# A change to a kernel

A Trainium2 kernel in Tile for eight cores. Each change is traced through the code before it is run; then its result is given, and at the end why.

## The inputs

From the reference program:

~~~python
D_MODEL = 1024
BATCH = 1
SEQ = 1024
DEPTH = 1
CTX_LEN = 256
GRID_W = 64
RG_WIDTH = D_MODEL
RG_HEADS = 8
RG_HEAD_DIM = RG_WIDTH // RG_HEADS
RG_C = 8.0
CONV_WIDTH = 4
CONV_PAD_LO = 1
S5_WIDTH = D_MODEL
S5_GROUP = 16
S5_GROUPS = S5_WIDTH // S5_GROUP
S5_STATE = 64
DT_MIN = 1e-3
DT_MAX = 1e-1
MIX_WIDTH = RG_WIDTH + S5_WIDTH
IN_WIDTH = 2 * RG_WIDTH + S5_WIDTH
D_FF = 4 * D_MODEL
N_MOD = 6
DEEPNORM_ALPHA = (2.0 * DEPTH) ** 0.25
DEEPNORM_BETA = (8.0 * DEPTH) ** -0.25
LN_EPS = 1e-5
kernel_name = 'hybrid_rglru_s5_deepnorm_prefix_dit'
~~~

## The kernel

This version passes the check below. Parts that the changes do not touch are left out, as marked.

~~~python
import math
import numpy as np
import ml_dtypes
from concourse import mybir
import concourse.bass as bass
from concourse.libnrt import PhysicalAddress, logical_to_physical_core_id, get_dma_mask_from_physical
BF = mybir.dt.bfloat16
F32 = mybir.dt.float32
ACT = mybir.ActivationFunctionType
ALU = mybir.AluOpType
DEP = mybir.DependencyInfo(mybir.DependencyClass.Sync, mybir.DependencyReason.DATA)
ORD = mybir.DependencyInfo(mybir.DependencyClass.NoSync, mybir.DependencyReason.DATA)
G8 = [list(range(8))]
ALPHA = 2.0 ** 0.25
EPS = 1e-5
MAGIC = 1.5 * 2.0 ** 23
TWO_PI = 2.0 * math.pi
SIN_SCALE = TWO_PI * (1.0 - 3e-7)
CORES = ("core_a", "core_b", "hbm")
def input_shard_spec():
    s4 = (None, None, CORES, None)
    s5 = (None, None, CORES, None, None)
# ... lines 23 to 44 left out
class Peer:
    def __init__(self, src, dst):
        self.to = dict(pid=dst.pnc, routing_id=dst.rid, dma_engine_mask=get_dma_mask_from_physical(src.phys, dst.phys))
        self.inc = bin(self.to["dma_engine_mask"]).count("1")
def rank_pa(arm, rank):
    phys = logical_to_physical_core_id(arm.logical - arm.logical % 8 + rank, arm.node_id_4)
    return PhysicalAddress.from_phys(phys % 128, node_id=arm.node_id_4)
def constants():
    q = np.arange(8)
    expo = np.zeros((128, 33), np.float32)
    for par in range(2):
        expo[:64, par * 8:par * 8 + 8] = 15 - 2 * q - par
        expo[64:, par * 8:par * 8 + 8] = 2 * q + par
        expo[:64, 16 + par * 8:24 + par * 8] = 2 * q + 1 + par
        expo[64:, 16 + par * 8:24 + par * 8] = 16 - 2 * q - par
    cidx = np.broadcast_to(np.arange(80, dtype=np.float32), (128, 80))
    m16 = (np.arange(128)[:, None] % 16 == np.arange(16)[None, :]).astype(np.float32)
    return np.ascontiguousarray(np.concatenate([expo, cidx, m16], axis=1))
def kernel(tc, ins, outs):
    nc = tc.nc
    V, S, T, P, SP = nc.vector, nc.scalar, nc.tensor, nc.gpsimd, nc.sync
    pid = nc.partition_id()
    class Stream:
        def __init__(self, eng):
            self.eng, self.last, self.bb = eng, None, None
        def behind(self, ins):
            if self.last is not None and self.bb is nc.cur_bb:
                tc.add_manual_dep(ins, self.last.name, ORD, reason="order")
            self.last, self.bb = ins, nc.cur_bb
        def __getattr__(self, name):
            fn = getattr(self.eng, name)
            def call(*a, **k):
                r = fn(*a, **k)
                self.behind(r.ins)
                return r
            return call
    V, S, T, P, SP = (Stream(e) for e in (V, S, T, P, SP))
    def tt(out, a, b, op, eng=V):
        return eng.tensor_tensor(out, a, b, op)
    def ts(out, a, s1, op0, s2=None, op1=None, eng=V):
        if op1 is None:
            return eng.tensor_scalar(out, a, s1, None, op0)
        return eng.tensor_scalar(out, a, s1, s2, op0, op1)
    def after(later, earlier):
        tc.add_manual_dep(later.ins, earlier.ins.name, DEP, reason="pace")
        return later
    with tc.sbuf_pool(name="sb", bufs=1) as pool, tc.psum_pool(name="ps", bufs=8) as psp, \
            tc.tile_pool(name="dr", bufs=1, space=bass.MemoryType.DRAM) as dp:
        glu = pool.tile([128, 8, 1024], BF, name="glu")
        wo = pool.tile([128, 8, 1024], BF, name="wo")
        xtA = pool.tile([128, 8, 64], BF, name="xtA")
        xtB = pool.tile([128, 8, 64], BF, name="xtB")
        gT = pool.tile([128, 8, 128], BF, name="gT")
        rT = pool.tile([128, 8, 128], BF, name="rT")
        front = tc.sbuf_pool(name="front", bufs=1)
        fp = front.__enter__()
        def psum(shape, dt=F32):
            t = psp.tile(shape, dt, tag="ps", name="ps")
            return t
        def r8(ap):
            return ap.rearrange("(k p) -> k p", p=128)
        def ft(shape, name, dt=BF, tag=None):
            return fp.tile(shape, dt, name=name, tag=tag or name)
        vv = ft([128, 2, 8, 16, 16], "vv", tag="C")
        ada1 = ft([128, 8, 256], "ada1", tag="ada")
        pxv = ft([128, 2, 8, 16, 16], "pxv", tag="A")
        tmpa = ft([128, 8, 17, 16], "tmpa", tag="B")
        wsel = ft([128, 8, 240], "wsel", tag="wsel")
        xq = ft([128, 1024], "xq", tag="xq")
        cq = ft([32, 1024], "cq")
        xallA = ft([128, 8, 8, 64], "xallA")
        xallB = ft([128, 8, 8, 64], "xallB")
        xallC = ft([128, 8, 8, 32], "xallC")
        win = ft([128, 8, 3, 128], "win")
        winl = ft([128, 8, 3, 128], "winl")
        m1a = ft([128, 8, 4], "m1a", F32)
        m2a = pool.tile([128, 8, 4], F32, name="m2a")
        c1cm = tc.collective(replica_groups=G8, shared_outs=[t[:] for t in (xallA, xallB, xallC, m1a, rT, gT, m2a)], sems=7)
        c1 = c1cm.__enter__()
        def send(slot, tile, out, in_, **how):
            inc = c1.remote_dma_broadcast_einops(out, in_, remote_sem=c1.sems[slot], **how)
            c1.wait_inc(c1.sems[slot], inc, acquire=[tile[:]])
            P.last, P.bb = c1.last_trigger.ins, nc.cur_bb
            return c1.last_trigger
        def gather(slot, tile, out, in_):
            return send(slot, tile, out, in_, repeat="R p f -> S p R f")
        ident = pool.tile([128, 128], BF, name="ident")
        rowc = ft([16, 128], "rowc")
        rowa = ft([48, 128], "rowa")
        rows = ft([12, 128], "rows")
        prm = ft([8, 3, 2, 64], "prm")
        ldt = ft([8, 2], "ldt")
        cst = ft([128, 129], "cst", F32)
        expo, cidx, m16 = cst[:, 0:33], cst[:, 33:113], cst[:, 113:129]
        bb = ft([128, 2, 8, 16], "bb")
        cc = ft([128, 2, 2, 64], "cc")
        wg = ft([128, 4, 128], "wg")
        ada = ins["ada_w"][0].rearrange("(k p) c -> p k c", p=128)
        wv = ins["w_in"][0].rearrange("(k p) (s c) -> p k s c", p=128, s=3)
        SP.dma_start(out=xq[:], in_=ins["x"][0])
        S.dma_start(out=ident[:], in_=nc.inline_tensor(np.eye(128, dtype=ml_dtypes.bfloat16), name="eye_tab")[:, :])
        S.dma_start(out=rowc[0:8, :], in_=r8(ins["c"][0]))
        S.dma_start(out=rowc[8:16, :], in_=r8(ins["c_ctx"]))
        P.dma_start(out=ldt[:], in_=ins["s5_log_dt"][0].rearrange("d g -> g d"))
        P.dma_start(out=prm[:, 1], in_=ins["s5_a_im"][0].rearrange("d g p -> g d p"))
        P.dma_start(out=prm[:, 0], in_=ins["s5_a_re"][0].rearrange("d g p -> g d p"))
        P.dma_start(out=cst[:], in_=nc.inline_tensor(constants(), name="cst_tab")[:, :])
        S.dma_start(out=cq[:], in_=ins["ctx"][0])
        SP.dma_start(out=ada1[:], in_=ada[:, :, bass.ds(pid * 256, 256)])
        S.dma_start(out=rowa[:], in_=r8(ins["ada_b"][0]))
        SP.dma_start(out=win[:, :, 2, :], in_=wv[:, :, 2, bass.ds(pid * 128, 128)])
        P.dma_start(out=rows[5:7, :], in_=ins["rg_lambda"][0])
        P.dma_start(out=rows[7:9, :], in_=ins["rg_ba"][0])
        P.dma_start(out=rows[9:11, :], in_=ins["rg_bi"][0])
        P.dma_start(out=rows[0:4, :], in_=ins["conv_w"][0])
        P.dma_start(out=rows[4:5, :], in_=ins["conv_b"][:, :])
        P.dma_start(out=rows[11:12, :], in_=ins["s5_d"][:, :])
# ... lines 162 to 166 left out
        bz = ft([128, 2, 1152], "bz")
        rgx = ft([128, 1286], "rgx")
        kt_ = ft([128, 2, 16, 16], "kt_")
        halfpi = ft([128, 1], "halfpi", F32)
        ones = pool.tile([128, 128], BF, name="ones")
        epst = pool.tile([128, 1], F32, name="epst")
        one1 = pool.tile([1, 128], BF, name="one1")
# ... lines 174 to 187 left out
        ptc = psum([128, 16], BF)
        T.transpose(ptc[:], rowc[:], ident[0:16, 0:16])
        vc = ft([128, 16], "vc", F32)
        tnc = ft([128, 16], "tnc", F32)
        S.activation(tnc[:], ptc[:], ACT.Tanh, scale=0.5)
        V.tensor_copy(vc[:], ptc[:])
        S.copy(xtB[:], pxa[:, :, 64:128])
        sil = pool.tile([128, 2, 8], BF, name="sil")
        V.scalar_tensor_tensor(sil[:].rearrange("p a b -> p (a b)"), tnc[:], 1.0, vc[:], ALU.add, ALU.mult)
        V.tensor_copy(wsel[:, :, 112:128], ident[:].rearrange("p (g h) -> p g h", h=16))
        V.tensor_copy(prm[:, 2], ldt[:].unsqueeze(2).to_broadcast([8, 2, 64]))
        pp = psum([128, 3, 8], BF)
        for i in range(3):
            T.transpose(pp[:, i, :], prm[:, i].rearrange("g d p -> g (d p)"), ident[0:8, 0:8])
        pm = psum([128, 2, 2])
        for i in range(2):
            for k in range(8):
                T.matmul(pm[:, i, :], ada1[:, k, i * 128:(i + 1) * 128], sil[:, :, k], start=k == 0, stop=k == 7)
        pv = ft([128, 3, 8], "pv", F32)
        V.tensor_copy(pv[:], pp[:])
        are, aim = pv[:, 0], pv[:, 1]
        small = ft([128, 24, 8], "small", F32)
# ... lines 210 to 214 left out
        ts(Yt, Yt, 1.0 / TWO_PI, ALU.mult)
        ts(t0, Yt, MAGIC, ALU.add, MAGIC, ALU.subtract)
        tt(f1, Yt, t0, ALU.subtract)
        m1 = ft([128, 4], "m1", F32)
        ts(m1[:], pm[:].rearrange("p a b -> p (a b)"), 0.5, ALU.mult)
        gather(1, m1a, m1a[:], m1[:])
        xb_sent = gather(2, xallB, xallB[:].rearrange("p r k t -> p r (k t)"), xtB[:].rearrange("p k t -> p (k t)"))
        pxc = psum([128, 8, 32], BF)
        for k in range(8):
            T.transpose(pxc[:, k, :], cq[:, k * 128:(k + 1) * 128], ident[0:32, 0:32])
        pta = psum([128, 48], BF)
        T.transpose(pta[:], rowa[:], ident[0:48, 0:48])
        ptr_ = psum([128, 12], BF)
        T.transpose(ptr_[:], rows[:], ident[0:12, 0:12])
        pcc = psum([128, 2, 128], BF)
        for i in range(2):
            T.transpose(pcc[:, i, :], cc[:, i].rearrange("q d p -> q (d p)"), ident[:])
        xe = ft([128, 8, 33], "xe", F32)
        fe = ft([128, 8, 33], "fe", F32)
# ... lines 234 to 246 left out
        ab = pool.tile([128, 48], F32, name="ab")
# ... lines 248 to 250 left out
        S.activation(rho, X, ACT.Exp, scale=16.0)
        S.activation(th, X, ACT.Tanh, scale=0.5)
# ... lines 253 to 255 left out
        S.activation(siny, f1, ACT.Sin, scale=SIN_SCALE)
        S.activation(sy, f1, ACT.Sin, scale=SIN_SCALE / 2)
# ... lines 258 to 260 left out
        vec = pool.tile([128, 12], F32, name="vec")
        V.tensor_copy(vec[:], ptr_[:])
        def col(i):
            return vec[:, i:i + 1]
        half = ft([128, 5], "half", F32)
# ... lines 266 to 273 left out
        V.scalar_tensor_tensor(em1, th, 2.0, t0, ALU.mult, ALU.mult)
        m1f = ft([128, 2, 16], "m1f", F32)
        tt(m1f[:].rearrange("p b (r a) -> p r a b", a=2), m1a[:].rearrange("p r (a b) -> p r a b", a=2),
           ab[:, 0:16].rearrange("p (r a) -> p r a", a=2).unsqueeze(3).to_broadcast([128, 8, 2, 2]), ALU.add)
        sc1 = ft([128, 2, 8], "sc1", F32)
        ts(sc1[:], m1f[:, :, 8:16], 1.0, ALU.add)
        xtD = ft([128, 8, 32], "xtD")
        xtE = ft([128, 8, 32], "xtE", F32)
        tt(xtE[:], xtC[:], sc1[:, 1].unsqueeze(2).to_broadcast([128, 8, 32]), ALU.mult)
        tt(xtD[:], xtE[:], m1f[:, 1, 0:8].unsqueeze(2).to_broadcast([128, 8, 32]), ALU.add)
        xc_sent = gather(3, xallC, xallC[:].rearrange("p r k t -> p r (k t)"), xtD[:].rearrange("p k t -> p (k t)"))
        for k in range(8):
            ts(winl[:, k, 2], win[:, k, 2], sc1[:, 0, k:k + 1], ALU.mult)
        shb = ft([128, 8], "shb")
        V.tensor_copy(shb[:], m1f[:, 0, 0:8])
        def xrhs(k, h):
            return (xallA, xallB)[h][:, :, k, :]
        for s in (0, 1):
            after(SP.dma_start(out=win[:, :, s, :], in_=wv[:, :, s, bass.ds(pid * 128, 128)]), xc_sent)
        for d in range(2):
            SP.dma_start(out=wg[:, d], in_=ins["rg_wa"][0, d, 0])
            SP.dma_start(out=wg[:, 2 + d], in_=ins["rg_wi"][0, d, 0])
        pace = []
        def load(out, in_):
            d = SP.dma_start(out=out, in_=in_)
            after(d, pace[-4] if len(pace) >= 4 else xc_sent)
            pace.append(d)
        ada2 = ft([128, 8, 512], "ada2", tag="ada")
        for k in range(0, 8, 2):
            load(ada2[:, k:k + 2], ada[:, k:k + 2, bass.ds(pid * 512 + 2048, 512)])
        rowsb = pool.tile([72, 128], BF, name="rowsb")
        for off, n, cnt in ((0, "s5_glu_b", 8), (8, "b_out", 8), (16, "ln1_g", 8), (24, "ln1_b", 8), (32, "mlp_b2", 8), (40, "mlp_b1", 16)):
            SP.dma_start(out=rowsb[off:off + cnt, :], in_=r8(ins[n][0]))
        gv = ins["s5_glu_w"][0].rearrange("(k p) c -> p k c", p=128)
        wov = ins["w_out"][0].rearrange("(k p) c -> p k c", p=128)
        for k in range(8):
            load(glu[:, k], gv[:, k])
        for k in range(8):
            load(wo[:, k], wov[:, k])
        bias = ft([128, 3], "bias", F32)
        s5u = ft([128, 2, 8, 80], "s5u", tag="s5u")
        pb = psum([128, 3])
        pS = [psum([128, 8, 64]) for _ in range(2)]
        for k in range(8):
            T.matmul(pS[0][:], winl[:, k, 2, :], xrhs(k, 0), start=k == 0, stop=k == 7)
        for k in range(8):
            T.matmul(pb[:, 2:3], win[:, k, 2, :], shb[:, k:k + 1], start=k == 0, stop=k == 7)
        for k in range(8):
            T.matmul(pS[1][:], winl[:, k, 2, :], xrhs(k, 1), start=k == 0, stop=k == 7)
        pSc = psum([128, 256])
        for k in range(8):
            T.matmul(pSc[:], win[:, k, 2, :], xallC[:, :, k, :], start=k == 0, stop=k == 7)
        pw = ft([128, 2, 8, 33], "pw")
        tt(pw[:, 1], xe[:], sne[:], ALU.mult)
        tt(pw[:, 0], xe[:], cse[:], ALU.mult)
        V.tensor_copy(bias[:, 2:3], pb[:, 2:3])
        S.copy(pxv[:, 0], pw[:, 0, :, 0:16].unsqueeze(3).to_broadcast([128, 8, 16, 16]))
        S.activation(s5u[:, 0, :, 16:80], pS[0][:], ACT.Identity, bias=bias[:, 2:3])
        S.copy(pxv[:, 1], pw[:, 1, :, 0:16].unsqueeze(3).to_broadcast([128, 8, 16, 16]))
        tt(t0, sy, sy, ALU.mult)
        ts(cm1, t0, -2.0, ALU.mult)
        V.scalar_tensor_tensor(re, cm1, 1.0, em1, ALU.add, ALU.mult)
        V.scalar_tensor_tensor(im, em1, 1.0, siny, ALU.add, ALU.mult)
# ... lines 337 to 354 left out
        tt(bbar[:, 1], btmp[:, 2], btmp[:, 3], ALU.add)
        ts(nr[:], fr[:], MAGIC, ALU.add, MAGIC, ALU.subtract, eng=P)
        tt(fr[:], fr[:], nr[:], ALU.subtract, eng=P)
        rhoa = ft([128, 8, 80], "rhoa", F32)
        P.tensor_copy(rhoa[:], rho.unsqueeze(2).to_broadcast([128, 8, 80]))
        P.memset(rhoa[:, :, 0:1], 0.0)
        ct = ft([128, 3, 8, 16], "ct")
        S.copy(ct[:, 0].rearrange("p g h -> p (g h)"), pcc[:, 0])
        S.activation(ct[:, 1].rearrange("p g h -> p (g h)"), pcc[:, 1], ACT.Copy, scale=-1.0)
        S.activation(ct[:, 2].rearrange("p g h -> p (g h)"), pcc[:, 0], ACT.Copy, scale=-1.0)
        S.copy(s5u[:, :, :, 0:16], pSc[:].rearrange("p (c q k) -> p k q c", k=2, q=8))
        rots = ft([128, 8, 80], "rots")
        rotc = ft([128, 8, 80], "rotc")
        S.activation(rots[:], fr[:], ACT.Sin, scale=SIN_SCALE)
        S.activation(fr[:], fr[:], ACT.Abs)
        S.activation(rotc[:], fr[:], ACT.Sin, scale=-SIN_SCALE, bias=halfpi[:])
        vt = tmpa[:, :, 0:16]
        def bj(i):
            return bbar[:, i].unsqueeze(2).to_broadcast([128, 8, 16, 16])
        pj = [pxv[:, i] for i in range(2)]
        tt(vv[:, 0], pj[0], bj(0), ALU.mult)
        ts(s5u[:, 1, :, 16:80], pS[1][:], bias[:, 2:3], ALU.add)
        for k in range(8):
            ts(winl[:, k, 0], win[:, k, 0], sc1[:, 0, k:k + 1], ALU.mult)
        tt(vt, pj[1], bj(1), ALU.mult)
        tt(vv[:, 0], vv[:, 0], vt, ALU.subtract)
        tt(vv[:, 1], pj[0], bj(1), ALU.mult)
        tt(vt, pj[1], bj(0), ALU.mult)
        tt(vv[:, 1], vv[:, 1], vt, ALU.add)
        wy = ft([128, 2, 8, 17, 16], "wy")
        tmpc = ft([128, 8, 17, 16], "tmpc")
        def cj(i):
            return ct[:, i].unsqueeze(2).to_broadcast([128, 8, 17, 16])
        tt(wy[:, 1], pw[:, 0, :, 16:33].unsqueeze(3).to_broadcast([128, 8, 17, 16]), cj(1), ALU.mult, eng=P)
        tt(tmpc[:], pw[:, 1, :, 16:33].unsqueeze(3).to_broadcast([128, 8, 17, 16]), cj(2), ALU.mult, eng=P)
        tt(wy[:, 1], wy[:, 1], tmpc[:], ALU.add, eng=P)
        P.tensor_copy(bz[:].rearrange("p i (g x) -> p i g x", x=144)[:, :, :, 0:16], bbar[:])
        u5 = ft([128, 2, 8, 96], "u5")
        def u5part(kt, gq, eng):
            p = psum([128, 4, 80])
            for gi in range(4):
                for q in range(8):
                    T.matmul(p[:, gi], wsel[:, gq * 4 + gi, 112 - 16 * q:240 - 16 * q], s5u[:, kt, q, :], start=q == 0, stop=q == 7)
            (S.copy if eng is S else V.tensor_copy)(u5[:, kt, gq * 4:gq * 4 + 4, 0:80], p[:])
        u5part(0, 0, V)
        u5part(0, 1, V)
        lamn = ft([128, 2], "lamn", F32)
        s2 = ft([128, 2], "s2", F32)
        k4 = ft([128, 2], "k4", F32)
        S.activation(lamn[:], vec[:, 5:7], ACT.Softplus, scale=-1.0)
        gdum = ft([128, 1], "gdum", F32)
        S.activation(gdum[:], lamn[:, 0:1], ACT.Gelu_apprx_tanh)
        px = ft([128, 2, 8, 17, 16], "px", tag="A")
        dcw = ft([128, 4, 128], "dcw")
        for k in range(4):
            ts(dcw[:, k], ident[:], col(k), ALU.mult, 0.5, ALU.mult)
        ts(s2[:], lamn[:], -4.0, ALU.mult)
        ts(k4[:], lamn[:], 2.0, ALU.mult)
        for k in range(8):
            T.matmul(pb[:, 0:1], win[:, k, 0, :], shb[:, k:k + 1], start=k == 0, stop=k == 7)
        V.tensor_copy(bias[:, 0:1], pb[:, 0:1])
        for h in range(2):
            p = psum([128, 8, 64])
            for k in range(8):
                T.matmul(p[:], winl[:, k, 0, :], xrhs(k, h), start=k == 0, stop=k == 7)
            o = rgx[:, 260:1284].rearrange("p (r h w) -> p h r w", h=2, w=64)[:, h]
            if h == 0:
                S.activation(o, p[:], ACT.Identity, bias=bias[:, 0:1])
            else:
                ts(o, p[:], bias[:, 0:1], ALU.add)
        p = psum([128, 256])
        for k in range(8):
            T.matmul(p[:], win[:, k, 0, :], xallC[:, :, k, :], start=k == 0, stop=k == 7)
        S.copy(rgx[:, 1:257], p[:])
        for i in range(2):
            S.copy(px[:, i], pw[:, i, :, 16:33].unsqueeze(3).to_broadcast([128, 8, 17, 16]))
        u5part(1, 0, V)
        u5part(1, 1, V)
        V.tensor_copy(u5[:, :, :, 80:96], u5[:, :, :, 0:16])
        xc = ft([128, 1280], "xc", tag="cq")
        chunks = [(0, 256, 0), (256, 512, 259), (768, 512, 771)]
        for ci, (o, n, b0) in enumerate(chunks):
            p = psum([128, 512])
            for k in range(4):
                T.matmul(p[:, 0:n], dcw[:, k], rgx[:, b0 + k:b0 + k + n], start=k == 0, stop=k == 3)
            if ci == 1:
                ts(xc[:, o:o + n], p[:, 0:n], half[:, 0:1], ALU.add)
            else:
                S.activation(xc[:, o:o + n], p[:, 0:n], ACT.Identity, bias=half[:, 0:1])
        ws = ft([128, 2, 2, 8, 128], "ws", tag="W")
        for i in range(2):
            for kt in range(2):
                pw_ = psum([128, 8, 128], BF)
                for g in range(8):
                    T.transpose(pw_[:, g, :], vv[:, i, g, kt * 8:kt * 8 + 8, :].rearrange("p e h -> p (e h)"), ident[:])
                V.tensor_copy(ws[:, i, kt], pw_[:])
        tr = ft([128, 2, 1280], "tr")
        ti = ft([128, 2, 1280], "ti")
        def gate(w, dst, d):
            for (o, n, b0) in chunks:
                p = psum([128, 512])
                T.matmul(p[:, 0:n], wg[:, w + d], xc[:, o:o + n], start=True, stop=True)
                S.activation(dst[:, d, o:o + n], p[:, 0:n], ACT.Tanh, bias=half[:, 1 + w + d:2 + w + d])
        gate(0, tr, 0)
        sb = ft([128, 2, 8, 80], "sb_", tag="sb")
        for gq in range(2):
            for i in range(2):
                p = psum([128, 4, 80])
                for gi in range(4):
                    g = gq * 4 + gi
                    for kt in range(2):
                        T.matmul(p[0:64, gi], ws[:, i, kt, g, 0:64], u5[:, kt, g, 0:80], start=kt == 0, stop=kt == 1)
                    for kt in range(2):
                        T.matmul(p[64:128, gi], ws[:, i, kt, g, 64:128], u5[:, kt, g, 95:15:-1], start=kt == 0, stop=kt == 1)
                V.tensor_copy(sb[:, i, gq * 4:gq * 4 + 4], p[:])
        gate(0, tr, 1)
        gate(2, ti, 0)
        gate(2, ti, 1)
        gin = ft([128, 2, 8, 80], "gin", tag="gin")
        gt = ft([128, 2, 8, 80], "gt", tag="gt")
        rcb = rotc[:].unsqueeze(1).to_broadcast([128, 2, 8, 80])
        rsb = rots[:].unsqueeze(1).to_broadcast([128, 2, 8, 80])
        tt(gin[:], rcb, sb[:], ALU.mult)
        tt(gt[:], rsb, sb[:], ALU.mult)
# ... lines 479 to 490 left out
        for i, op in ((0, ALU.subtract), (1, ALU.add)):
            tt(hh5[0:64, i], hp[0:64, i], gt2[0:64, 1 - i], op)
            tt(hh5[64:128, i, :, ::-1], hp[64:128, i], gt2[64:128, 1 - i], op)
        tmpb = ft([128, 8, 17, 16], "tmpb", tag="B")
        tt(wy[:, 0], px[:, 0], cj(0), ALU.mult)
        tt(tmpb[:], px[:, 1], cj(1), ALU.mult)
        tt(wy[:, 0], wy[:, 0], tmpb[:], ALU.add)
        pm = psum([128, 4])
        for i in range(4):
            for k in range(8):
                T.matmul(pm[:, i:i + 1], ada2[:, k, i * 128:(i + 1) * 128], sil[:, 0, k:k + 1], start=k == 0, stop=k == 7)
        m2 = pool.tile([128, 4], F32, name="m2")
        ts(m2[:], pm[:], 0.5, ALU.mult)
        gather(6, m2a, m2a[:], m2[:])
        pk = [psum([128, 17, 16]) for _ in range(2)]
        for g in range(8):
            for i in range(2):
                for d in range(2):
                    ps_ = slice(d * 64, d * 64 + 64)
                    T.matmul(pk[d][:], bz[ps_, i, g * 128:(g + 1) * 128], wy[ps_, i, g], start=g == 0 and i == 0, stop=g == 7 and i == 1)
        kmid = ft([128, 16], "kmid", F32)
        V.tensor_copy(kt_[:, 0, 0:7], pk[1][:, 1:8])
        V.tensor_copy(kt_[:, 0, 8:15], pk[0][:, 8:15])
        V.tensor_copy(kt_[:, 1, 0:8], pk[1][:, 8:16])
        V.tensor_copy(kt_[:, 1, 8:16], pk[0][:, 0:8])
        V.scalar_tensor_tensor(kmid[:], m16, col(11), pk[0][:, 16], ALU.mult, ALU.add)
        tt(kt_[:, 0, 7], kmid[:], pk[1][:, 16], ALU.add)
        scr = dp.tile([2, 128, 256], BF, name="scr")
        P.dma_start(out=scr[:].rearrange("u p x -> p u x"), in_=kt_[:].rearrange("p u l h -> p u (l h)"))
        wkk = ft([128, 2, 8, 144], "wkk", tag="wsel")
        for j in range(8):
            o = (7 - j) * 16
            P.dma_start(out=wkk[j * 16:(j + 1) * 16].rearrange("p u g x -> p (u g) x"), in_=scr[:, :, o:o + 144].rearrange("u (g c) x -> c (u g) x", c=16))
        a_ = ft([128, 2, 1280], "a_", F32, tag="W")
        uu = ft([128, 2, 1280], "uu", tag="A")
        for k in range(8):
            ts(winl[:, k, 1], win[:, k, 1], sc1[:, 0, k:k + 1], ALU.mult)
        for k in range(8):
            T.matmul(pb[:, 1:2], win[:, k, 1, :], shb[:, k:k + 1], start=k == 0, stop=k == 7)
        V.tensor_copy(bias[:, 1:2], pb[:, 1:2])
        gg = ft([128, 1024], "gg", tag="fr")
        for h in range(2):
            p = psum([128, 8, 64])
            for k in range(8):
                T.matmul(p[:], winl[:, k, 1, :], xrhs(k, h), start=k == 0, stop=k == 7)
            S.activation(gg[:].rearrange("p (r h w) -> p h r w", h=2, w=64)[:, h], p[:], ACT.Gelu_apprx_tanh, bias=bias[:, 1:2])
        for d in range(2):
            S.activation(uu[:, d], tr[:, d], ACT.Tanh, scale=k4[:, d:d + 1], bias=k4[:, d:d + 1])
        for d in range(2):
            V.scalar_tensor_tensor(ti[:, d], ti[:, d], 1.0, xc[:], ALU.add, ALU.mult)
        gs = ft([128, 8, 2, 64], "gs", tag="s5u")
        for mt in range(2):
            p = psum([128, 8, 64])
            for g in range(8):
                o = p[:, g]
                for i in range(2):
                    e0 = 8 * mt
                    T.matmul(o, wy[:, i, g, e0:e0 + 8, :].rearrange("p l h -> p (l h)"), hh5[:, i, g, :], start=i == 0, stop=False)
                for kt in range(2):
                    wk = wkk[:, 0, g, 0:128] if mt == kt else wkk[:, 1, g, 0:128] if mt < kt else wkk[:, 1, g, 16:144]
                    T.matmul(o, wk, u5[:, kt, g, 16:80], start=False, stop=kt == 1)
            S.activation(gs[:, :, mt, :], p[:], ACT.Gelu_apprx_tanh)
        send(5, gT, gT[:], gs[:].rearrange("p g h w -> p g (h w)"), rearrange="R (S h) g c -> S (g h) R c", sizes={"h": 16})
        ptb = psum([128, 56], BF)
        T.transpose(ptb[:], rowsb[0:56, :], ident[0:56, 0:56])
        vecb = pool.tile([128, 56], F32, name="vecb")
        V.tensor_copy(vecb[:], ptb[:])
        glub, bout, l1g, l1b, mb2, mb1 = (vecb[:, a:b] for a, b in ((0, 8), (8, 16), (16, 24), (24, 32), (32, 40), (40, 56)))
        md = pool.tile([128, 32], F32, name="md")
        tt(md[:], m2a[:].rearrange("p r f -> p (r f)"), ab[:, 16:48], ALU.add)
        g1, sh2, sc2, g2 = md[:, 0:8], md[:, 8:16], md[:, 16:24], md[:, 24:32]
        gb, g1h, glubh, gu, bu, gb2, ga2 = (pool.tile([128, 8], F32, name=n) for n in ("gb", "g1h", "glubh", "gu", "bu", "gb2", "ga2"))
# ... lines 563 to 572 left out
        base = pool.tile([128, 8, 128], BF, name="base")
# ... lines 574 to 597 left out
        wo2 = tp.tile([128, 8, 1024], BF, name="wo2")
        for k in range(8):
            load(wo2[:, k], wov[:, 8 + k])
        w1 = [tp.tile([128, 8, 512], BF, name=f"w1_{i}") for i in range(4)]
        w2 = [tp.tile([128, 4, 1024], BF, name=f"w2_{i}") for i in range(4)]
# ... lines 603 to 610 left out
        lrow = tp.tile([1, 2, 1024], BF, name="lrow")
        for i, n in enumerate(("ln2_g", "ln2_b")):
            P.dma_start(out=lrow[:, i], in_=ins[n][:, :])
        grow = tp.tile([128, 2, 1024], BF, name="grow")
# ... lines 615 to 619 left out
        s5T = tp.tile([128, 8, 128], BF, name="s5T")
        sg = tp.tile([128, 8, 128], BF, name="sg")
# ... lines 622 to 629 left out
        warm = tp.tile([128, 1], F32, name="warm")
        S.activation(warm[:], sg[:, 7, 0:1], ACT.Abs_reciprocal_sqrt, bias=epst[:])
        base1 = tp.tile([128, 8, 128], F32, name="base1")
# ... lines 633 to 639 left out
        vb1 = tp.tile([128, 8, 128], BF, name="vb1")
        sq = tp.tile([128, 8, 128], BF, name="sq")
# ... lines 642 to 653 left out
        msq = tp.tile([128, 128], F32, name="msq")
        mean = tp.tile([128, 128], BF, name="mean")
        var = tp.tile([128, 128], F32, name="var")
        rs = tp.tile([128, 128], BF, name="rs")
# ... lines 658 to 661 left out
        n1 = tp.tile([128, 8, 128], BF, name="n1")
        u2 = tp.tile([128, 8, 128], BF, name="u2")
        u2p = tp.tile([128, 8, 128], BF, name="u2p")
        sendp = tp.tile([128, 8, 128], F32, name="sendp")
        recvp = tp.tile([128, 8, 128], F32, name="recvp")
        oa = tp.tile([128, 2, 8, 512], BF, name="oa")
# ... lines 668 to 677 left out
        with tc.collective(replica_groups=G8, shared_outs=[u2p[:], recvp[:], oa[:]], sems=4) as cl:
# ... lines 679 to 682 left out
            base2 = tp.tile([128, 8, 128], F32, name="base2")
            for k in range(8):
                ts(base2[:, k], n1[:, k], ga2[:, k:k + 1], ALU.mult, gb2[:, k:k + 1], ALU.add, eng=P)
            hm = tp.tile([128, 16, 2, 128], BF, name="hm")
# ... lines 687 to 707 left out
            v2 = tp.tile([128, 8, 128], BF, name="v2")
            sq2 = tp.tile([128, 8, 128], BF, name="sq2")
# ... lines 710 to 721 left out
            st = tp.tile([128, 4], F32, name="st")
# ... lines 723 to 726 left out
            ot = tp.tile([128, 2, 512], BF, name="ot")
# ... lines 728 to 740 left out
~~~

## The check

Each version is built for the chip and then run in the instruction-level simulator with its race detector on. The run must end, and the outputs must be finite and agree with the reference within bounds. A version can fail by a data race, a semaphore race, a deadlock, NaN or inf, wrong values, a read of memory that it has not written, or a refusal by the build. The simulator fills memory that was never written with NaN and refuses most reads of bytes that still belong to an earlier tile. Tile gives a tile its slot at its first write; tiles of one tag take their slots in the order in which the code first writes them, while other ready work may be reordered; a deadlock over slots is found when the kernel is built. The race detector takes semaphore waits and drains, with what follows from them, as order. Queue order serves between TensorE's matmuls and transposes, except in the row-tile case below; on another engine it does not order a compute instruction's write after an earlier compute instruction's read, whatever the distance. It also counts as data races, when nothing orders them, two engines on one PSUM bank and 32-partition quadrant, reads included; two matmuls from different row tiles of one tiling mode into one bank and quadrant; and two Pool instructions in which different Q7 cores both read or both write the same 16 partitions, the cores being counted from each operand's start partition. A wait on an engine's compute instruction covers its earlier compute instructions. Most reads of SBUF or PSUM bytes last written under another tensor's name are refused, padding included.

## Change 1, to the kernel above

~~~diff
--- before.py
+++ after.py
@@ -108,15 +108,15 @@
         vv = ft([128, 2, 8, 16, 16], "vv", tag="C")
         ada1 = ft([128, 8, 256], "ada1", tag="ada")
         pxv = ft([128, 2, 8, 16, 16], "pxv", tag="A")
-        tmpa = ft([128, 8, 17, 16], "tmpa", tag="B")
-        wsel = ft([128, 8, 240], "wsel", tag="wsel")
-        xq = ft([128, 1024], "xq", tag="xq")
-        cq = ft([32, 1024], "cq")
         xallA = ft([128, 8, 8, 64], "xallA")
         xallB = ft([128, 8, 8, 64], "xallB")
         xallC = ft([128, 8, 8, 32], "xallC")
         win = ft([128, 8, 3, 128], "win")
         winl = ft([128, 8, 3, 128], "winl")
+        tmpa = ft([128, 8, 17, 16], "tmpa", tag="B")
+        wsel = ft([128, 8, 240], "wsel", tag="wsel")
+        xq = ft([128, 1024], "xq", tag="xq")
+        cq = ft([32, 1024], "cq")
         m1a = ft([128, 8, 4], "m1a", F32)
         m2a = pool.tile([128, 8, 4], F32, name="m2a")
         c1cm = tc.collective(replica_groups=G8, shared_outs=[t[:] for t in (xallA, xallB, xallC, m1a, rT, gT, m2a)], sems=7)
@@ -145,13 +145,13 @@
         S.dma_start(out=ident[:], in_=nc.inline_tensor(np.eye(128, dtype=ml_dtypes.bfloat16), name="eye_tab")[:, :])
         S.dma_start(out=rowc[0:8, :], in_=r8(ins["c"][0]))
         S.dma_start(out=rowc[8:16, :], in_=r8(ins["c_ctx"]))
-        P.dma_start(out=ldt[:], in_=ins["s5_log_dt"][0].rearrange("d g -> g d"))
-        P.dma_start(out=prm[:, 1], in_=ins["s5_a_im"][0].rearrange("d g p -> g d p"))
-        P.dma_start(out=prm[:, 0], in_=ins["s5_a_re"][0].rearrange("d g p -> g d p"))
+        S.dma_start(out=ldt[:], in_=ins["s5_log_dt"][0].rearrange("d g -> g d"))
+        S.dma_start(out=prm[:, 1], in_=ins["s5_a_im"][0].rearrange("d g p -> g d p"))
+        S.dma_start(out=prm[:, 0], in_=ins["s5_a_re"][0].rearrange("d g p -> g d p"))
         P.dma_start(out=cst[:], in_=nc.inline_tensor(constants(), name="cst_tab")[:, :])
-        S.dma_start(out=cq[:], in_=ins["ctx"][0])
+        P.dma_start(out=cq[:], in_=ins["ctx"][0])
+        P.dma_start(out=rowa[:], in_=r8(ins["ada_b"][0]))
         SP.dma_start(out=ada1[:], in_=ada[:, :, bass.ds(pid * 256, 256)])
-        S.dma_start(out=rowa[:], in_=r8(ins["ada_b"][0]))
         SP.dma_start(out=win[:, :, 2, :], in_=wv[:, :, 2, bass.ds(pid * 128, 128)])
         P.dma_start(out=rows[5:7, :], in_=ins["rg_lambda"][0])
         P.dma_start(out=rows[7:9, :], in_=ins["rg_ba"][0])
@@ -196,13 +196,17 @@
         V.scalar_tensor_tensor(sil[:].rearrange("p a b -> p (a b)"), tnc[:], 1.0, vc[:], ALU.add, ALU.mult)
         V.tensor_copy(wsel[:, :, 112:128], ident[:].rearrange("p (g h) -> p g h", h=16))
         V.tensor_copy(prm[:, 2], ldt[:].unsqueeze(2).to_broadcast([8, 2, 64]))
-        pp = psum([128, 3, 8], BF)
-        for i in range(3):
-            T.transpose(pp[:, i, :], prm[:, i].rearrange("g d p -> g (d p)"), ident[0:8, 0:8])
         pm = psum([128, 2, 2])
         for i in range(2):
             for k in range(8):
                 T.matmul(pm[:, i, :], ada1[:, k, i * 128:(i + 1) * 128], sil[:, :, k], start=k == 0, stop=k == 7)
+        m1 = ft([128, 4], "m1", F32)
+        ts(m1[:], pm[:].rearrange("p a b -> p (a b)"), 0.5, ALU.mult)
+        gather(1, m1a, m1a[:], m1[:])
+        xb_sent = gather(2, xallB, xallB[:].rearrange("p r k t -> p r (k t)"), xtB[:].rearrange("p k t -> p (k t)"))
+        pp = psum([128, 3, 8], BF)
+        for i in range(3):
+            T.transpose(pp[:, i, :], prm[:, i].rearrange("g d p -> g (d p)"), ident[0:8, 0:8])
         pv = ft([128, 3, 8], "pv", F32)
         V.tensor_copy(pv[:], pp[:])
         are, aim = pv[:, 0], pv[:, 1]
@@ -215,10 +219,6 @@
         ts(Yt, Yt, 1.0 / TWO_PI, ALU.mult)
         ts(t0, Yt, MAGIC, ALU.add, MAGIC, ALU.subtract)
         tt(f1, Yt, t0, ALU.subtract)
-        m1 = ft([128, 4], "m1", F32)
-        ts(m1[:], pm[:].rearrange("p a b -> p (a b)"), 0.5, ALU.mult)
-        gather(1, m1a, m1a[:], m1[:])
-        xb_sent = gather(2, xallB, xallB[:].rearrange("p r k t -> p r (k t)"), xtB[:].rearrange("p k t -> p (k t)"))
         pxc = psum([128, 8, 32], BF)
         for k in range(8):
             T.transpose(pxc[:, k, :], cq[:, k * 128:(k + 1) * 128], ident[0:32, 0:32])
@@ -284,6 +284,8 @@
         xc_sent = gather(3, xallC, xallC[:].rearrange("p r k t -> p r (k t)"), xtD[:].rearrange("p k t -> p (k t)"))
         for k in range(8):
             ts(winl[:, k, 2], win[:, k, 2], sc1[:, 0, k:k + 1], ALU.mult)
+        for k in range(8):
+            ts(winl[:, k, 0], win[:, k, 0], sc1[:, 0, k:k + 1], ALU.mult)
         shb = ft([128, 8], "shb")
         V.tensor_copy(shb[:], m1f[:, 0, 0:8])
         def xrhs(k, h):
@@ -320,9 +322,22 @@
             T.matmul(pb[:, 2:3], win[:, k, 2, :], shb[:, k:k + 1], start=k == 0, stop=k == 7)
         for k in range(8):
             T.matmul(pS[1][:], winl[:, k, 2, :], xrhs(k, 1), start=k == 0, stop=k == 7)
+        for k in range(8):
+            T.matmul(pb[:, 0:1], win[:, k, 0, :], shb[:, k:k + 1], start=k == 0, stop=k == 7)
+        pR = [psum([128, 8, 64]) for _ in range(2)]
+        for h in range(2):
+            for k in range(8):
+                T.matmul(pR[h][:], winl[:, k, 0, :], xrhs(k, h), start=k == 0, stop=k == 7)
         pSc = psum([128, 256])
         for k in range(8):
             T.matmul(pSc[:], win[:, k, 2, :], xallC[:, :, k, :], start=k == 0, stop=k == 7)
+        pRc = psum([128, 256])
+        for k in range(8):
+            T.matmul(pRc[:], win[:, k, 0, :], xallC[:, :, k, :], start=k == 0, stop=k == 7)
+        pm = psum([128, 4])
+        for i in range(4):
+            for k in range(8):
+                T.matmul(pm[:, i:i + 1], ada2[:, k, i * 128:(i + 1) * 128], sil[:, 0, k:k + 1], start=k == 0, stop=k == 7)
         pw = ft([128, 2, 8, 33], "pw")
         tt(pw[:, 1], xe[:], sne[:], ALU.mult)
         tt(pw[:, 0], xe[:], cse[:], ALU.mult)
@@ -330,6 +345,7 @@
         S.copy(pxv[:, 0], pw[:, 0, :, 0:16].unsqueeze(3).to_broadcast([128, 8, 16, 16]))
         S.activation(s5u[:, 0, :, 16:80], pS[0][:], ACT.Identity, bias=bias[:, 2:3])
         S.copy(pxv[:, 1], pw[:, 1, :, 0:16].unsqueeze(3).to_broadcast([128, 8, 16, 16]))
+        ts(s5u[:, 1, :, 16:80], pS[1][:], bias[:, 2:3], ALU.add)
         tt(t0, sy, sy, ALU.mult)
         ts(cm1, t0, -2.0, ALU.mult)
         V.scalar_tensor_tensor(re, cm1, 1.0, em1, ALU.add, ALU.mult)
@@ -362,7 +378,6 @@
         S.copy(ct[:, 0].rearrange("p g h -> p (g h)"), pcc[:, 0])
         S.activation(ct[:, 1].rearrange("p g h -> p (g h)"), pcc[:, 1], ACT.Copy, scale=-1.0)
         S.activation(ct[:, 2].rearrange("p g h -> p (g h)"), pcc[:, 0], ACT.Copy, scale=-1.0)
-        S.copy(s5u[:, :, :, 0:16], pSc[:].rearrange("p (c q k) -> p k q c", k=2, q=8))
         rots = ft([128, 8, 80], "rots")
         rotc = ft([128, 8, 80], "rotc")
         S.activation(rots[:], fr[:], ACT.Sin, scale=SIN_SCALE)
@@ -373,14 +388,20 @@
             return bbar[:, i].unsqueeze(2).to_broadcast([128, 8, 16, 16])
         pj = [pxv[:, i] for i in range(2)]
         tt(vv[:, 0], pj[0], bj(0), ALU.mult)
-        ts(s5u[:, 1, :, 16:80], pS[1][:], bias[:, 2:3], ALU.add)
-        for k in range(8):
-            ts(winl[:, k, 0], win[:, k, 0], sc1[:, 0, k:k + 1], ALU.mult)
+        V.tensor_copy(bias[:, 0:1], pb[:, 0:1])
+        rgo = rgx[:, 260:1284].rearrange("p (r h w) -> p h r w", h=2, w=64)
+        S.activation(rgo[:, 0], pR[0][:], ACT.Identity, bias=bias[:, 0:1])
+        ts(rgo[:, 1], pR[1][:], bias[:, 0:1], ALU.add)
+        dcw = ft([128, 4, 128], "dcw")
+        for k in range(4):
+            ts(dcw[:, k], ident[:], col(k), ALU.mult, 0.5, ALU.mult)
         tt(vt, pj[1], bj(1), ALU.mult)
         tt(vv[:, 0], vv[:, 0], vt, ALU.subtract)
         tt(vv[:, 1], pj[0], bj(1), ALU.mult)
         tt(vt, pj[1], bj(0), ALU.mult)
         tt(vv[:, 1], vv[:, 1], vt, ALU.add)
+        S.copy(s5u[:, :, :, 0:16], pSc[:].rearrange("p (c q k) -> p k q c", k=2, q=8))
+        S.copy(rgx[:, 1:257], pRc[:])
         wy = ft([128, 2, 8, 17, 16], "wy")
         tmpc = ft([128, 8, 17, 16], "tmpc")
         def cj(i):
@@ -396,41 +417,24 @@
                 for q in range(8):
                     T.matmul(p[:, gi], wsel[:, gq * 4 + gi, 112 - 16 * q:240 - 16 * q], s5u[:, kt, q, :], start=q == 0, stop=q == 7)
             (S.copy if eng is S else V.tensor_copy)(u5[:, kt, gq * 4:gq * 4 + 4, 0:80], p[:])
-        u5part(0, 0, V)
-        u5part(0, 1, V)
+        px = ft([128, 2, 8, 17, 16], "px")
+        for i in range(2):
+            S.copy(px[:, i], pw[:, i, :, 16:33].unsqueeze(3).to_broadcast([128, 8, 17, 16]))
         lamn = ft([128, 2], "lamn", F32)
         s2 = ft([128, 2], "s2", F32)
         k4 = ft([128, 2], "k4", F32)
         S.activation(lamn[:], vec[:, 5:7], ACT.Softplus, scale=-1.0)
         gdum = ft([128, 1], "gdum", F32)
         S.activation(gdum[:], lamn[:, 0:1], ACT.Gelu_apprx_tanh)
-        px = ft([128, 2, 8, 17, 16], "px", tag="A")
-        dcw = ft([128, 4, 128], "dcw")
-        for k in range(4):
-            ts(dcw[:, k], ident[:], col(k), ALU.mult, 0.5, ALU.mult)
+        for k in range(8):
+            S.activation(winl[:, k, 1], win[:, k, 1], ACT.Copy, scale=sc1[:, 0, k:k + 1])
+        u5part(0, 0, V)
+        u5part(0, 1, V)
         ts(s2[:], lamn[:], -4.0, ALU.mult)
         ts(k4[:], lamn[:], 2.0, ALU.mult)
-        for k in range(8):
-            T.matmul(pb[:, 0:1], win[:, k, 0, :], shb[:, k:k + 1], start=k == 0, stop=k == 7)
-        V.tensor_copy(bias[:, 0:1], pb[:, 0:1])
-        for h in range(2):
-            p = psum([128, 8, 64])
-            for k in range(8):
-                T.matmul(p[:], winl[:, k, 0, :], xrhs(k, h), start=k == 0, stop=k == 7)
-            o = rgx[:, 260:1284].rearrange("p (r h w) -> p h r w", h=2, w=64)[:, h]
-            if h == 0:
-                S.activation(o, p[:], ACT.Identity, bias=bias[:, 0:1])
-            else:
-                ts(o, p[:], bias[:, 0:1], ALU.add)
-        p = psum([128, 256])
-        for k in range(8):
-            T.matmul(p[:], win[:, k, 0, :], xallC[:, :, k, :], start=k == 0, stop=k == 7)
-        S.copy(rgx[:, 1:257], p[:])
-        for i in range(2):
-            S.copy(px[:, i], pw[:, i, :, 16:33].unsqueeze(3).to_broadcast([128, 8, 17, 16]))
-        u5part(1, 0, V)
-        u5part(1, 1, V)
-        V.tensor_copy(u5[:, :, :, 80:96], u5[:, :, :, 0:16])
+        m2 = pool.tile([128, 4], F32, name="m2")
+        ts(m2[:], pm[:], 0.5, ALU.mult)
+        gather(6, m2a, m2a[:], m2[:])
         xc = ft([128, 1280], "xc", tag="cq")
         chunks = [(0, 256, 0), (256, 512, 259), (768, 512, 771)]
         for ci, (o, n, b0) in enumerate(chunks):
@@ -441,13 +445,6 @@
                 ts(xc[:, o:o + n], p[:, 0:n], half[:, 0:1], ALU.add)
             else:
                 S.activation(xc[:, o:o + n], p[:, 0:n], ACT.Identity, bias=half[:, 0:1])
-        ws = ft([128, 2, 2, 8, 128], "ws", tag="W")
-        for i in range(2):
-            for kt in range(2):
-                pw_ = psum([128, 8, 128], BF)
-                for g in range(8):
-                    T.transpose(pw_[:, g, :], vv[:, i, g, kt * 8:kt * 8 + 8, :].rearrange("p e h -> p (e h)"), ident[:])
-                V.tensor_copy(ws[:, i, kt], pw_[:])
         tr = ft([128, 2, 1280], "tr")
         ti = ft([128, 2, 1280], "ti")
         def gate(w, dst, d):
@@ -456,6 +453,42 @@
                 T.matmul(p[:, 0:n], wg[:, w + d], xc[:, o:o + n], start=True, stop=True)
                 S.activation(dst[:, d, o:o + n], p[:, 0:n], ACT.Tanh, bias=half[:, 1 + w + d:2 + w + d])
         gate(0, tr, 0)
+        gate(0, tr, 1)
+        u5part(1, 0, V)
+        u5part(1, 1, V)
+        V.tensor_copy(u5[:, :, :, 80:96], u5[:, :, :, 0:16])
+        tmpb = ft([128, 8, 17, 16], "tmpb", tag="B")
+        tt(wy[:, 0], px[:, 0], cj(0), ALU.mult)
+        tt(tmpb[:], px[:, 1], cj(1), ALU.mult)
+        tt(wy[:, 0], wy[:, 0], tmpb[:], ALU.add)
+        gate(2, ti, 0)
+        gate(2, ti, 1)
+        ws = ft([128, 2, 2, 8, 128], "ws", tag="W")
+        for i in range(2):
+            for kt in range(2):
+                pw_ = psum([128, 8, 128], BF)
+                for g in range(8):
+                    T.transpose(pw_[:, g, :], vv[:, i, g, kt * 8:kt * 8 + 8, :].rearrange("p e h -> p (e h)"), ident[:])
+                V.tensor_copy(ws[:, i, kt], pw_[:])
+        pk = [psum([128, 17, 16]) for _ in range(2)]
+        for g in range(8):
+            for i in range(2):
+                for d in range(2):
+                    ps_ = slice(d * 64, d * 64 + 64)
+                    T.matmul(pk[d][:], bz[ps_, i, g * 128:(g + 1) * 128], wy[ps_, i, g], start=g == 0 and i == 0, stop=g == 7 and i == 1)
+        kmid = ft([128, 16], "kmid", F32)
+        V.tensor_copy(kt_[:, 0, 0:7], pk[1][:, 1:8])
+        V.tensor_copy(kt_[:, 0, 8:15], pk[0][:, 8:15])
+        V.tensor_copy(kt_[:, 1, 0:8], pk[1][:, 8:16])
+        V.tensor_copy(kt_[:, 1, 8:16], pk[0][:, 0:8])
+        V.scalar_tensor_tensor(kmid[:], m16, col(11), pk[0][:, 16], ALU.mult, ALU.add)
+        tt(kt_[:, 0, 7], kmid[:], pk[1][:, 16], ALU.add)
+        scr = dp.tile([2, 128, 256], BF, name="scr")
+        P.dma_start(out=scr[:].rearrange("u p x -> p u x"), in_=kt_[:].rearrange("p u l h -> p u (l h)"))
+        wkk = ft([128, 2, 8, 144], "wkk", tag="wsel")
+        for j in range(8):
+            o = (7 - j) * 16
+            P.dma_start(out=wkk[j * 16:(j + 1) * 16].rearrange("p u g x -> p (u g) x"), in_=scr[:, :, o:o + 144].rearrange("u (g c) x -> c (u g) x", c=16))
         sb = ft([128, 2, 8, 80], "sb_", tag="sb")
         for gq in range(2):
             for i in range(2):
@@ -467,9 +500,6 @@
                     for kt in range(2):
                         T.matmul(p[64:128, gi], ws[:, i, kt, g, 64:128], u5[:, kt, g, 95:15:-1], start=kt == 0, stop=kt == 1)
                 V.tensor_copy(sb[:, i, gq * 4:gq * 4 + 4], p[:])
-        gate(0, tr, 1)
-        gate(2, ti, 0)
-        gate(2, ti, 1)
         gin = ft([128, 2, 8, 80], "gin", tag="gin")
         gt = ft([128, 2, 8, 80], "gt", tag="gt")
         rcb = rotc[:].unsqueeze(1).to_broadcast([128, 2, 8, 80])
@@ -491,40 +521,6 @@
         for i, op in ((0, ALU.subtract), (1, ALU.add)):
             tt(hh5[0:64, i], hp[0:64, i], gt2[0:64, 1 - i], op)
             tt(hh5[64:128, i, :, ::-1], hp[64:128, i], gt2[64:128, 1 - i], op)
-        tmpb = ft([128, 8, 17, 16], "tmpb", tag="B")
-        tt(wy[:, 0], px[:, 0], cj(0), ALU.mult)
-        tt(tmpb[:], px[:, 1], cj(1), ALU.mult)
-        tt(wy[:, 0], wy[:, 0], tmpb[:], ALU.add)
-        pm = psum([128, 4])
-        for i in range(4):
-            for k in range(8):
-                T.matmul(pm[:, i:i + 1], ada2[:, k, i * 128:(i + 1) * 128], sil[:, 0, k:k + 1], start=k == 0, stop=k == 7)
-        m2 = pool.tile([128, 4], F32, name="m2")
-        ts(m2[:], pm[:], 0.5, ALU.mult)
-        gather(6, m2a, m2a[:], m2[:])
-        pk = [psum([128, 17, 16]) for _ in range(2)]
-        for g in range(8):
-            for i in range(2):
-                for d in range(2):
-                    ps_ = slice(d * 64, d * 64 + 64)
-                    T.matmul(pk[d][:], bz[ps_, i, g * 128:(g + 1) * 128], wy[ps_, i, g], start=g == 0 and i == 0, stop=g == 7 and i == 1)
-        kmid = ft([128, 16], "kmid", F32)
-        V.tensor_copy(kt_[:, 0, 0:7], pk[1][:, 1:8])
-        V.tensor_copy(kt_[:, 0, 8:15], pk[0][:, 8:15])
-        V.tensor_copy(kt_[:, 1, 0:8], pk[1][:, 8:16])
-        V.tensor_copy(kt_[:, 1, 8:16], pk[0][:, 0:8])
-        V.scalar_tensor_tensor(kmid[:], m16, col(11), pk[0][:, 16], ALU.mult, ALU.add)
-        tt(kt_[:, 0, 7], kmid[:], pk[1][:, 16], ALU.add)
-        scr = dp.tile([2, 128, 256], BF, name="scr")
-        P.dma_start(out=scr[:].rearrange("u p x -> p u x"), in_=kt_[:].rearrange("p u l h -> p u (l h)"))
-        wkk = ft([128, 2, 8, 144], "wkk", tag="wsel")
-        for j in range(8):
-            o = (7 - j) * 16
-            P.dma_start(out=wkk[j * 16:(j + 1) * 16].rearrange("p u g x -> p (u g) x"), in_=scr[:, :, o:o + 144].rearrange("u (g c) x -> c (u g) x", c=16))
-        a_ = ft([128, 2, 1280], "a_", F32, tag="W")
-        uu = ft([128, 2, 1280], "uu", tag="A")
-        for k in range(8):
-            ts(winl[:, k, 1], win[:, k, 1], sc1[:, 0, k:k + 1], ALU.mult)
         for k in range(8):
             T.matmul(pb[:, 1:2], win[:, k, 1, :], shb[:, k:k + 1], start=k == 0, stop=k == 7)
         V.tensor_copy(bias[:, 1:2], pb[:, 1:2])
@@ -534,10 +530,14 @@
             for k in range(8):
                 T.matmul(p[:], winl[:, k, 1, :], xrhs(k, h), start=k == 0, stop=k == 7)
             S.activation(gg[:].rearrange("p (r h w) -> p h r w", h=2, w=64)[:, h], p[:], ACT.Gelu_apprx_tanh, bias=bias[:, 1:2])
+        a_ = ft([128, 2, 1280], "a_", F32, tag="W")
+        uu = ft([128, 2, 1280], "uu", tag="px")
         for d in range(2):
             S.activation(uu[:, d], tr[:, d], ACT.Tanh, scale=k4[:, d:d + 1], bias=k4[:, d:d + 1])
-        for d in range(2):
-            V.scalar_tensor_tensor(ti[:, d], ti[:, d], 1.0, xc[:], ALU.add, ALU.mult)
+        ts(ti[:, 0], ti[:, 0], 1.0, ALU.add)
+        tt(ti[:, 0], ti[:, 0], xc[:], ALU.mult)
+        tt(ti[:, 1], ti[:, 1], xc[:], ALU.mult, eng=P)
+        tt(ti[:, 1], ti[:, 1], xc[:], ALU.add, eng=P)
         gs = ft([128, 8, 2, 64], "gs", tag="s5u")
         for mt in range(2):
             p = psum([128, 8, 64])
~~~

### Trace

1. The diff, in its order.
   - Hunk 1: `tmpa`, `wsel`, `xq`, `cq` are declared after `winl`. Tags and shapes are unchanged.
   - Hunk 2: `ldt` and `prm` loads go from P to S. `cq` and `rowa` loads go from S to P.
   - Hunks 3 and 4: `m1` and the sends on slots 1 and 2 move before `pp`, so PSUM tile `pm` comes before `pp`.
   - Hunk 5: a loop writing `winl[:, k, 0]` from `win[:, k, 0]` is added right after the one for index 2, before `shb`.
   - Hunk 6: PSUM tiles `pR` (two), `pRc` and the second `pm` join `pb`, `pS`, `pSc`.
   - Hunks 7 to 9: the `s5u` write from `pS[1]` comes earlier, the `pSc` copy later. `rgx` is filled from `pR` and `pRc`, `dcw` moves up, and the old `winl` 0 loop is removed.
   - Hunk 10: `px` gets its own tag, `winl[:, k, 1]` is written on S, and `m2` with send 6 comes earlier.
   - Hunks 11 to 14: gates, `u5part`, `tmpb`, `ws`, `pk`, `kt_`, `scr` and `wkk` are reordered.
   - Hunk 15: `uu` takes tag `px`. The `ti` arithmetic is split between V and P.

2. Hunk 1. Does the declaration order matter? A tile takes its slot at its first write, and no tag or shape changes. Every core runs the same program, so the shared outputs stay alike across cores.

3. Hunk 2. Do the moved loads need a cast, which only SWDGE does? `prm` and `ldt` are bf16, and the DRAM dtypes are not printed. `rowa` and `xq`, also bf16, were loaded through S and SP, and `ln1_g` through SP beside `ln2_g` through P. That pattern suggests bf16 inputs throughout, though it does not prove it for `s5_a_re`. Moving `cq` and `rowa` to P is legal for a plain copy. The readers (`T.transpose(pxc...)`, `T.transpose(pta...)`) are still traced after the loads.

4. Hunks 3 and 4. `m1` reads `pm`, which is written just above it. Send 2 reads `xtB`, written by `S.copy(xtB[:], pxa[:, :, 64:128])` earlier. Slots 1 and 2 keep their semaphores and their order. Every operand is written before it is read.

5. Hunk 5. The new lines are:
   `for k in range(8): ts(winl[:, k, 0], win[:, k, 0], sc1[:, 0, k:k + 1], ALU.mult)`.
   The question is who writes `win[:, k, 0]` before this. The load near the top is `SP.dma_start(out=win[:, :, 2, :], in_=wv[:, :, 2, ...])`, index 2 only. The load for the other two is
   `for s in (0, 1): after(SP.dma_start(out=win[:, :, s, :], ...), xc_sent)`.
   In the new text the order is `xc_sent`, the `winl` 2 loop, the `winl` 0 loop, `shb`, `def xrhs`, and then this load. So the load is traced after the read.

6. Could Tile still place the load first? Dependencies come from the access history in traced order. The V read of `win[:, 0, 0]` is recorded first and the DMA write second, so the tracked edge is write-after-read: the DMA is held until the V instruction is done. The read has no earlier writer to wait for.

7. By hand, with row length 3 * 128 per k:
   - k = 0 reads elements 0 to 127 of the partition's 3072. The index 2 load filled 256 to 383.
   - k = 4 reads 1536 to 1663. The filled range is 1792 to 1919.
   - k = 7 reads 2688 to 2815. The filled range is 2944 to 3071.
   No trip touches a loaded byte. `win` has its own tag (`tag or name`) and is among the first tiles of `front`, so no earlier tile lies under it. These bytes have never been written.

8. Might an omitted line load index 0? Lines 162 to 166 stand in the load region and are not shown. `bb` and `cc` have no printed load, so theirs belong somewhere there. The printed load covers s = 0 in full and is paced after `xc_sent`, which would be a pointless second load if an earlier one existed. The old reader, `ts(winl[:, k, 0], ...)` after `tt(vv[:, 0], ...)`, followed that printed load; the diff removes it. Nothing recomputes `winl[:, :, 0]` afterwards.

9. Where the bytes go: `T.matmul(pR[h][:], winl[:, k, 0, :], xrhs(k, h), ...)` consumes `winl` 0. `rgx` takes the result, then `xc`, the gates and `rT`. With memory filled with NaN, the multiplication by `sc1` stays NaN and would spread to the output. The matmul on `pb[:, 0:1]` and the one into `pRc` read `win` 0 after the load, so they are sound.

10. Hunk 6, PSUM slots. `pcc` is still held for `ct`, and `pb`, `pS` 0 and 1, `pR` 0 and 1, `pSc`, `pRc` bring the count to 8. The second `pm` is the ninth. Can its slot come free? `pS[0]` is released by `S.activation(s5u[:, 0, :, 16:80], pS[0][:], ...)`, which needs `bias[:, 2:3]` and the S copies of `pw`. None of them depends on `pm`, so there is no cycle in the printed lines. In `pb`, column 0's `start` clears bits, not the finished data in column 2, as the Trainium skill's PSUM page states.

11. Does `pm` wait for something behind it? Its `ada2` loads are paced after `xc_sent` and need `ada1` released by the first `pm` matmuls, which come earlier. This closes.

12. Hunks 7 to 14. `wkk` shares tag `wsel`: the last reader of `wsel` is `u5part(1, 1, V)`, now before the first `wkk` DMA. `tmpb` follows the last use of `tmpa` (`vt`). `a_` follows the `ws` readers in the `sb` matmuls. `px` is written before `tmpb` reads it. `winl[:, k, 1]` on S is traced after the index 1 load, and the Trainium skill's ScalarE page allows a per-partition pointer as scale.

13. Hunk 15. `uu` reuses tag `px` after `tt(tmpb[:], px[:, 1], ...)`, its last reader. On P, `ti*xc` then `+xc` equals `(ti+1)*xc`; both operands are in SBUF, and each Q7 core stays on its own 16 partitions. The new tag adds 8704 bytes while tag A falls to 8192, a net 8192; the full total cannot be formed from the printed lines.

14. Weighing. The read in step 5 is met on every schedule, because the only printed writer is traced later and held behind it. The cast question of step 3 and the space total are merely open. The first failure forecast is the V read of `win[:, k, 0]` before anything has written it. Its symptom would be NaN, but the defect itself is a read of memory never written.

Verdict before the run: it reads memory that it has not written, or goes out of bounds (chance of passing: 4 in 100).

### Result

The version read memory that it had not written, or went out of bounds.

~~~text
concourse.bass_interp.WorkerFailure: Worker process crashed during simulation: 1 (exit code 1), 2 (exit code 1), 3 (exit code 1), 4 (exit code 1), 5 (exit code 1), 6 (exit code 1), 7 (exit code 1), 8 (exit code 1)
Worker 1 raised RuntimeError: Attempt to read data for sbuf tensor win_124 (id: 18) accessed memory that's uninitialized
(The other workers' errors are in this exception's `raised`, and on stderr.)
~~~

## Trying a fix

Step 5 found this fault. The message names `win_124`, the tile `win`, which the added `winl[:, k, 0]` loop reads before its index 0 load. The loop must be traced after that load yet before the `pR` matmuls; moving it there keeps the hoist.

~~~diff
--- before.py
+++ after.py
@@ -285,6 +285,4 @@
         for k in range(8):
             ts(winl[:, k, 2], win[:, k, 2], sc1[:, 0, k:k + 1], ALU.mult)
-        for k in range(8):
-            ts(winl[:, k, 0], win[:, k, 0], sc1[:, 0, k:k + 1], ALU.mult)
         shb = ft([128, 8], "shb")
         V.tensor_copy(shb[:], m1f[:, 0, 0:8])
@@ -293,4 +291,6 @@
         for s in (0, 1):
             after(SP.dma_start(out=win[:, :, s, :], in_=wv[:, :, s, bass.ds(pid * 128, 128)]), xc_sent)
+        for k in range(8):
+            ts(winl[:, k, 0], win[:, k, 0], sc1[:, 0, k:k + 1], ALU.mult)
         for d in range(2):
             SP.dma_start(out=wg[:, d], in_=ins["rg_wa"][0, d, 0])
~~~

The V reads now follow the index 0 load, which waits only for `xc_sent`, so V waits without a cycle. The index 1 reader on S already follows its load. The failing version reached simulation, so slots and space were accepted, and no tile is added. The remaining risk is a race or a wrong value that the crash hid, in the reordered PSUM work or in left-out lines. A pass is likely. Chance of passing: 82 in 100.

The patched version passed the check.

The pass confirms that tracing the loop after its load cures the read, and that nothing else it hid fails the check; no chip ran it. The hoist ahead of `pR` stays. Given up is the loop's place before `shb`: later V work now queues behind the load. "waits only for `xc_sent`" is false: `Stream` also orders that load behind earlier SP DMAs. No run tested the reordered hunks singly.

## Why change 1 failed

The deciding rule is stated under "The check": a version fails by a read of memory that it has not written. In the passing kernel the loop stood after `tt(vv[:, 0], pj[0], bj(0), ALU.mult)`, past the load in the text, so Tile tracked a read after write and V waited for the DMA. On a chip (not run) `winl` index 0 would be computed from leftover SBUF bytes and feed `pR`, giving wrong results.

The trace in hindsight. The forecast was right, by the right cause. Steps 5 and 6 decided it, and the ranges of step 7 recount correctly. Step 14 is false in "Its symptom would be NaN": the simulator refused the read itself, so no NaN reached an output. Step 9's "would spread to the output" is false for the same reason. Step 10 is false in a detail that decides nothing: of the two S copies of `pw`, only the one into `pxv[:, 0]` stands before the activation that reads `pS[0]`, and the one into `pxv[:, 1]` follows it. Step 8 rested on left-out lines 162 to 166. The two runs together show that they hold no full load of index 0: the patch moved only the loop that reads index 0, and the refusal went away. Step 9's path to `rT` also rests on unseen lines. The patched version keeps the moved DMAs, the nine PSUM tiles and the `px` tag, and it passed, which settles for the build and simulator the doubts of steps 3, 10 and 13.

To carry over. When a change moves a reader of one slice of a tile earlier, find the write of that very slice, here a load, and check that it is traced before the reader. A write of another slice does not count, and Tile holds a write traced later behind the read.
